# A change to a kernel

A Trainium2 kernel in raw Bass. Each change is traced through the code before it is run; then its result is given, and at the end why.

## The inputs

From the reference program:

~~~python
D_MODEL = 1024
BATCH = 1
SEQ = 1024
DEPTH = 1
MIX_WIDTH = D_MODEL
ATT_WIDTH = MIX_WIDTH // 2
POOL_WIDTH = MIX_WIDTH - ATT_WIDTH
HEAD_DIM = 64
N_Q_HEADS = ATT_WIDTH // HEAD_DIM
N_KV_HEADS = 2
Q_PER_KV = N_Q_HEADS // N_KV_HEADS
KV_WIDTH = N_KV_HEADS * HEAD_DIM
Q_BLOCK = 128
GRID_W = 64
AXIS_ROPE_DIM = HEAD_DIM // 2
ROPE_THETA = 10000.0
POOL_WINDOWS = (2, 4, 8, 16)
N_POOL_GROUPS = len(POOL_WINDOWS)
POOL_GROUP_DIM = POOL_WIDTH // N_POOL_GROUPS
IN_PROJ_WIDTH = ATT_WIDTH + 2 * KV_WIDTH + POOL_WIDTH
D_FF = 2816
CONV_W = 3
N_MOD = 6
EPS = 1e-6
CTX_LEN = 256
W_CONV = 512
W_FNO = 512
N_FGROUPS = 4
N_HEADS = 8
W_ATTN = N_HEADS * HEAD_DIM
WIN_H = 8
WIN_W = 16
Q_BLOCK_W = 16
K_BLOCK_W = 2 * WIN_W
N_BRANCH = 3
NEG_INF = -1e30
D_IN = 4 * W_CONV + 2 * W_FNO + 4 * W_ATTN + N_BRANCH * D_MODEL
KV_LO = 4 * W_CONV + 2 * W_FNO + W_ATTN
KV_HI = KV_LO + 2 * W_ATTN
_drawn_inputs = setup_inputs
def setup_inputs(seed=0):
    out = dict(first_inputs(seed))
    for name, value in second_inputs(seed + 1).items():
        if name != "x":
            out[name + "_2"] = value
    return out
def setup_inputs(seed=0):
    import zlib
    import numpy as np
    out = dict(_drawn_inputs(seed))
    spreads = {}
    factors = {'b_ada': 5.099,
     'norm1_g': 8.0,
     'q_norm_g': 8.0,
     'k_norm_g': 8.0,
     'pool_scale': 2.876,
     'norm2_g': 8.0,
     'conv_b': 8.0,
     'ctx_2': 6.136,
     'c_ctx_2': 2.859,
     'norm_g_2': 3.98,
     'b_ada_2': 8.0,
     'b_in_2': 8.0,
     'b_conv_2': 64.0,
     'rpb_2': 200.0}
    for name, (base, spread) in spreads.items():
        noise = np.random.default_rng([zlib.crc32(name.encode()), seed]).standard_normal(out[name].shape)
        drawn = base * np.exp(spread * noise) if base else spread * noise
        out[name] = __import__('jax').numpy.asarray(drawn.astype(out[name].dtype))
    for name, factor in factors.items():
        out[name] = (out[name] * factor).astype(out[name].dtype)
    return out
~~~

## The kernel

This version passes the check below. Parts that the changes do not touch are left out, as marked.

~~~python
import math
from contextlib import ExitStack, contextmanager
import numpy as np
import concourse.bass as bass
from concourse import mybir
F32 = mybir.dt.float32
F32R = mybir.dt.float32r
ACT = mybir.ActivationFunctionType
ALU = mybir.AluOpType
AX = mybir.AxisListType
P = 128
D = 1024
T = 1024
KD = D // P
TT = T // P
HALF = 512
HD = 64
NQ, NKV = 8, 2
# ... lines 19 to 21 left out
POOL_W = (2, 4, 8, 16)
# ... lines 23 to 26 left out
NLOC = 12 * KW
NB = GRID // QW
EPS = 1e-6
NEG = -1e30
FEW = 16
KCS = [min(max(n * QW - 8, 0), GRID - KW) for n in range(NB)]
KIND = [0, 1, 1, 2]
SCALE = HD ** -0.5
NKEY = NLOC + CTX
# ... lines 36 to 41 stand in the diff
IN_ORDER = ("k", "v", "p0", "q0", "p1", "m0", "q1", "p2", "m1", "q2", "p3", "m2", "q3", "m3")
MIX_AT = [IN_ORDER.index(f"m{g}") for g in range(4)]
POOL_AT = [IN_ORDER.index(f"p{g}") for g in range(4)]
TURN_AT = [IN_ORDER.index(name) for name in ("k", "q0", "q1", "q2", "q3")]
MIXES, POOLS = {n: g for g, n in enumerate(MIX_AT)}, {n: g for g, n in enumerate(POOL_AT)}
TURNS = {n: m for m, n in enumerate(TURN_AT)}
ADA_LATE, ADA_FFN, PER_CHUNK = list(range(24, 40)), [*range(40, 48), *range(60, 72)], 5
ADA2_AT = {0: 3, 1: 3, 3: 3, 6: 3}
N_UP, N_DOWN = [], []
# ... lines 51 to 60 left out
N_GA = N_A + 16
N_OUT2 = N_GA + 16
# ... lines 63 to 76 left out
        self.eng, self.sem, self.done, self.before = eng, sem, 0, 0
# ... lines 78 to 84 left out
        first = self.done
# ... lines 86 to 89 left out
        self.before, self.done = 0, first + count * each
def build(nc, A, out):
    ctx = ExitStack()
    with ctx:
# ... lines 94 to 96 left out
        def sem(name):
            return ctx.enter_context(nc.semaphore(name))
        XT = at("XT", 0, [P, KD, T])
        QN = at("QN", 0, [P, 4, T])
        KN = at("KN", 16, [P, T])
        VN = at("VN", 20, [P, T])
# ... lines 103 to 106 left out
        QST = [at(f"QST{s}", 24 + 4 * s, [P, NQ, P], F32R) for s in range(2)]
        HH = at("HH", 32, [P, KD, T], F32R)
        HL = at("HL", 64, [P, KD, T], F32R)
        SQ = [at(f"SQ{s}", 64 + 4 * s, [P, T]) for s in range(2)]
        PTH = at("PTH", 32, [P, TT, 4, P], F32R)
        PTL = at("PTL", 48, [P, TT, 4, P], F32R)
        EX = [at(f"EX{s}", kb, [P, T]) for s, kb in enumerate((64, 68, 16, 20))]
        VTOK = at("VTOK", 72, [P, TT, NKV, P], F32R)
# ... lines 115 to 121 left out
        SQS = at("SQS", 72, [P, T])
# ... lines 123 to 131 left out
        PAD = 8
# ... lines 133 to 137 left out
        SQC = at("SQC", 120, [P, KD, CTX])
# ... lines 139 to 154 left out
        VW = at("VW", 20, [P, 8, P])
# ... lines 156 to 167 left out
        XT2 = at("XT2", 32, [P, KD, T])
# ... lines 169 to 175 left out
        WH = [at(f"WH{s}", 168 + 4 * s, [P, KD, P], F32R) for s in range(2)]
        WL = [at(f"WL{s}", 176 + 4 * s, [P, KD, P], F32R) for s in range(2)]
        EV = [at(f"EV{s}", 184 + 4 * s, [P, T]) for s in range(2)]
        CV = [at(f"CV{s}", 192 + 4 * s, [P, T]) for s in range(2)]
        XN = (CV[0], CV[1], EV[0])
# ... lines 181 to 185 left out
        MOD1 = at("MOD1", small, [P, 48])
        MOD2 = at("MOD2", small + 0.1875, [P, 24, 2])
        A1 = at("A1", small + 0.375, [P, KD])
        A2 = at("A2", small + 0.40625, [P, KD])
        A3 = at("A3", small + 0.4375, [P, KD, 2])
        SD = at("SD", small + 0.59375, [P, TT])
        RS = at("RS", small + 0.625, [P, TT])
# ... lines 193 to 197 left out
        MX = at("MX", small + 1.40625, [P, 8])
        NBI = at("NBI", small + 1.4375, [P, 8])
        SUM = at("SUM", small + 1.46875, [P, 8])
# ... lines 201 to 203 left out
        def vec(name, j=0, w=1):
            c = VCOL[name] + j
            return VEC[:, c:c + w] if isinstance(j, int) else VEC[:, bass.ds(c, w)]
        def con(name, w, j=0):
            return CON[:, CCOL[name] + j:CCOL[name] + j + w]
        ident, one, eps, zero = con("ident", P), con("one", 1), con("eps", 1), con("zero", 1)
        acc = ctx.enter_context(nc.psum_tensor("acc", [P, 2, T], F32))
        turn = ctx.enter_context(nc.psum_tensor("turn", [P, T], F32))
        bank6 = ctx.enter_context(nc.psum_tensor("bank6", [P, HALF], F32))
        bank7 = ctx.enter_context(nc.psum_tensor("bank7", [P, HALF], F32))
        turns = [turn[:, 0:HALF], turn[:, HALF:], bank7[:, :]]
        consts_in, x_in, rope_in = sem("consts_in"), [sem(f"x_in{k}") for k in range(KD)], sem("rope_in")
# ... lines 216 to 221 left out
        w_hi, w_split = sem("w_hi"), sem("w_split")
        acc_done, acc_read, post_done = sem("acc_done"), sem("acc_read"), sem("post_done")
        act_step, dve_step, pool_step = sem("act_step"), sem("dve_step"), sem("pool_step")
        sq_ready, sq_used = sem("sq_ready"), sem("sq_used")
# ... lines 226 to 231 stand in the diff
            sem("ksd_ready"), sem("qsd_ready"), sem("pooled"), sem("plh_ready"), sem("pll_ready"))
        mixh_ready = sem("mixh_ready")
        khi_ready, klo_ready, kst_act, kst_dve = sem("khi_ready"), sem("klo_ready"), sem("kst_act"), sem("kst_dve")
# ... lines 235 to 259 left out
        out_ready, out_sent = sem("out_ready"), sem("out_sent")
# ... lines 261 to 269 left out
        def _(sp):
# ... lines 271 to 340 left out
            for g, gk in enumerate(GROUPS):
# ... lines 342 to 357 left out
                if g == 2:
                    sp.wait_ge(acc_done, N_UP[2])
# ... lines 360 to 364 left out
                name, first = ("w8", w8) if gk == KD else ("w6", 0)
                with sp.Fori(0, 4) as it:
                    for s in range(2):
                        load_w(it * 2 + (N_DOWN[g] + s), s, name, it * 2 + (first + s), gk)
                if gk == KD:
                    w8 += KD
            for s in range(2):
                load_w(N_ATT2 + s, s, "w8", w8 + s, KD)
# ... lines 373 to 379 stand in the diff
                load_w(N_ATT2 + 2 + s, s, "w8", w8 + 2 + s, KD)
            with sp.Fori(1, 4) as it:
                for s in range(2):
                    load_w(it * 4 + (N_ATT2 + s), s, "w8", it * 4 + (w8 + s), KD)
                for j in range(2):
                    src = A["bias"][bass.ds(it * 2 + j, 1), :, :, :].rearrange("a p k n -> (a p) k n")
# ... lines 386 to 413 left out
            for s in range(2):
                load_w(N_OUT2 + s, s, "w8", w8 + s, KD)
            sp.wait_ge(acc_done, N_OUT2 - 1)
            sp.dma_start(XT2[:, :, :], out.rearrange("k p t -> p k t")).then_inc(x_back, 16)
# ... lines 418 to 427 stand in the diff
            def split_w(n, slot, k, first=False):
                pool.wait_ge(w_in[slot], (n - slot) * 8 + 16)
                if not first:
                    pool.wait_ge(acc_done, n - 1)
                f, h = WF[slot][:, :, :].rearrange("p k n -> p (k n)"), WH[slot][:, :, :].rearrange("p k n -> p (k n)")
                pool.tensor_tensor(h[:, 0:FEW], f[:, 0:FEW], zero.to_broadcast([P, FEW]), ALU.add).then_inc(w_hi, 1)
                pool.tensor_scalar(h[:, FEW:k * P], f[:, FEW:k * P], 1.0, 1.0, ALU.mult, ALU.mult).then_inc(w_hi, 1)
                pool.wait_ge(w_hi, n * 2 + 2)
                pool.tensor_tensor(WL[slot][:, 0:k, :], WF[slot][:, 0:k, :], WH[slot][:, 0:k, :].bitcast(F32),
                                   ALU.subtract).then_inc(w_split, 1)
# ... lines 438 to 516 left out
        def _(pe):
            def context_gemm(context, slot, k_n=KD):
                for k in range(k_n):
                    for w, x in ((WH, HCH), (WH, HCL), (WL, HCH)):
                        pe.matmul(context[:, 0:CTX], w[slot][:, k, :], x[:, k, :],
                                  start=(k == 0 and w is WH and x is HCH), stop=(k == k_n - 1 and w is WL))
            def first_pair(n, q, context=None):
                pe.wait_ge(w_split, n + 2)
                if n >= 2:
                    pe.wait_ge(acc_read, n)
                if context is not None:
                    context_gemm(context, 0)
                def products(k, s, w, x):
                    for c in range(2):
                        mm = pe.matmul(acc[:, s, HALF * c:HALF * c + HALF], w[s][:, k, :], x[:, k, HALF * c:HALF * c + HALF],
                                       start=(k == 0 and w is WH and x is HH), stop=(k == KD - 1 and x is HL))
                    return mm
                for k in range(KD - 1):
                    pe.wait_ge(hh_ready, q * KD + k + 1)
                    for s in range(2):
                        products(k, s, WH, HH)
                        products(k, s, WL, HH)
                    pe.wait_ge(hl_ready, q * KD + k + 1)
                    for s in range(2):
                        products(k, s, WH, HL)
                pe.wait_ge(hh_ready, q * KD + KD)
                pe.wait_ge(hl_ready, q * KD + KD)
                for s in range(2):
# ... lines 545 to 550 stand in the diff
                    pe.wait_ge(acc_read, n - 1)
                if context is not None:
                    context_gemm(context, slot, k_n)
                for k in range(k_n):
                    if k == k_n - 1 and last_chunk is not None:
                        pe.wait_ge(post_done, last_chunk)
                    for w, x in ((WH, hi), (WH, lo), (WL, hi)):
                        for c in range(2):
                            last = pe.matmul(acc[:, slot, HALF * c:HALF * c + HALF], w[slot][:, k, :],
# ... lines 560 to 573 stand in the diff
            stats(0, SQ1[:, 0, :])
            spread_rs(0)
            def rotate(m):
                n = TURN_AT[m]
                pe.wait_ge(sqh_ready, m + 1)
                if m == 0:
                    for c in range(2):
                        mm = pe.matmul(turn[:, HALF * c:HALF * c + HALF], con("headmean", P),
                                       CV[n % 2][:, HALF * c:HALF * c + HALF], start=True, stop=True)
                    mm.then_inc(kms_done, 1)
                    pe.wait_ge(ksd_ready, 1)
                else:
                    for t in range(TT):
                        mm = pe.matmul(bank6[:, 64 + t * NQ + 2 * (m - 1):64 + t * NQ + 2 * m],
# ... lines 588 to 591 left out
                for c in range(2):
                    mm = pe.matmul(turn[:, HALF * c:HALF * c + HALF], con("rot", P), EV[n % 2][:, HALF * c:HALF * c + HALF],
# ... lines 594 to 597 left out
            for n in range(2, N_OUT1):
                if n in MIXES:
# ... lines 600 to 603 left out
                    for w, x in ((WH, PLH), (WH, PLL), (WL, PLH)):
                        for c in range(2):
                            mm = pe.matmul(acc[:, n % 2, HALF * c:HALF * c + HALF], w[n % 2][:, 0, :],
# ... lines 607 to 621 left out
            def scores(it, u):
# ... lines 623 to 628 left out
                for ks in (KSH, KSL):
                    for c in range(2):
                        mm = pe.matmul(acc[:, u % 2, HALF * c:HALF * c + HALF], QST[s][:, h, :],
                                       ks[:, h // 4, HALF * c:HALF * c + HALF], start=(ks is KSH), stop=(ks is KSL))
                mm.then_inc(scores_done, 1)
            def attend(it, last):
                for u in range(16):
# ... lines 636 to 639 left out
                    for h in range(2):
                        q = 2 * u + h
                        pe.wait_ge(ptl_ready, now + (h if q >= 2 else h + 1))
                        for k in range(4 * h, 4 * h + 4):
                            mm = pe.transpose(turns[q % 3][:, P * (k % 4):P * (k % 4) + P], EX[u % 4][:, P * k:P * k + P], ident)
                        mm.then_inc(pt_done, 1)
                    if u % 2 == 1:
# ... lines 647 to 651 left out
                        for k in range(TT):
                            if k % 4 == 0:
                                pe.wait_ge(ptl_ready, now + (2 + k // 4 + 1))
                            for x in (PTH, PTL):
                                mm = pe.matmul(bank6[:, P * c:P * c + 2 * P], VTOK[:, k, b % 2, :], x[:, k, c:c + 2, :],
                                               start=(k == 0 and x is PTH), stop=(k == TT - 1 and x is PTL))
                        mm.then_inc(pv_done, 1)
            pe.matmul(bank6[0:1, 0:1], one, one, start=True, stop=True).then_inc(pv_done, 2)
            for u in range(3):
                scores(0, u)
            with pe.Fori(0, 3) as it:
# ... lines 663 to 665 left out
            pe.wait_ge(ml_ready, 9)
            pe.wait_ge(mh_ready, 8)
            pe.wait_ge(exp_done, 64)
# ... lines 669 to 684 stand in the diff
                if g == 2:
                    pe.wait_ge(csq_ready, 1)
                    for t in range(2):
                        for k in range(KD):
                            mm = pe.matmul(bank6[:, 16 + t:17 + t], SQC[:, k, P * t:P * t + P], one,
                                           start=(k == 0), stop=(k == KD - 1))
                    mm.then_inc(cstat_done, 1)
                with pe.Fori(1, gk) as it:
                    for s in range(2):
                        gemm(it * 2 + (N_UP[g] + s), s, HH, HL)
                if g == 2:
                    pe.wait_ge(crs_ready, 1)
                    for t in range(2):
                        mm = pe.matmul(turn[:, P * t:P * t + P], RC2[:, t:t + 1].to_broadcast([P, P]), ident,
                                       start=True, stop=True)
                    mm.then_inc(crb_done, 1)
# ... lines 701 to 707 stand in the diff
                    pe.wait_ge(exp2_done, u0)
                    pe.wait_ge(o2_ready, u0)
# ... lines 710 to 722 stand in the diff
                    for c in range(c0, c1):
                        mm = pe.transpose(turn[:, P * (c - c0):P * (c - c0) + P], VT2[:, P * c:P * c + P], ident)
                    mm.then_inc(vt2_done, 1)
# ... lines 726 to 730 left out
                def scores(u):
                    j, half, c = u // 8, u // 4 % 2, u % NB
                    a = acc[:, u % 2, :]
                    if u < 2:
                        pe.wait_ge(acc_read, n + 4)
                        pe.wait_ge(q2_split, pair * 2 + 2)
# ... lines 737 to 746 left out
                def turn_probs(u):
# ... lines 748 to 750 left out
                    for h, ks in enumerate(PARTS):
                        if u > 0:
                            pe.wait_ge(pt2_ready, 2 * u0 + (2 * u + h - 1))
                        for k in ks:
                            mm = pe.transpose(turn[:, part_col(k):part_col(k) + P], EX2[u % 3][:, P * k:P * k + P], ident)
                        mm.then_inc(pt2_done, 1)
                def values(u):
                    half, c = u // 4 % 2, u % NB
# ... lines 759 to 782 left out
            COS_T, SIN_T = DFT[:, 0:4 * HALF], DFT[:, 4 * HALF:8 * HALF]
# ... lines 784 to 794 left out
            def tokens(it):
# ... lines 796 to 799 left out
                for t in range(4):
                    mm = pe.matmul(bank6[:, :], VW[:, 4 + t, :], SIN_T[:, HALF * t:HALF * t + HALF], start=(t == 0), stop=(t == 3))
# ... lines 802 to 812 left out
            def gates(n0, hi, lo, sem_, value):
                with pe.Fori(0, KD) as it:
                    gemm(it * 2 + n0, 0, HH, HL)
                    pe.wait_ge(sem_, value)
                    gemm(it * 2 + (n0 + 1), 1, hi, lo, 4)
            gates(N_GF, BRH, BRL, post_done, N_GF)
            gates(N_GC, CBH, CBL, cbl_ready, 1)
            with pe.Fori(0, 8) as it:
                for s in range(2):
                    gemm(it * 2 + (N_A + s), s, HH, HL)
# ... lines 823 to 829 stand in the diff
            def evac_wait(n):
                act.wait_ge(acc_done, n + 1)
# ... lines 832 to 847 stand in the diff
            act.wait_ge(consts_in, 32)
            act.wait_ge(cond_in, 16)
            act.activation(C1A[:, :], C1A[:, :], ACT.Silu).then_inc(cond_ready, 1)
            root(0)
            modulate(0, lambda k: MOD1[:, k:k + 1])
# ... lines 853 to 855 left out
            def pool_first(g):
                act.wait_ge(pooled, g + 1)
                if g > 0:
                    act.wait_ge(acc_done, MIX_AT[g - 1] + 1)
                act.activation(PLH[:, :], UP[:, PAD:PAD + T], ACT.Copy).then_inc(plh_ready, 1)
            for n in range(N_OUT1):
                evac_wait(n)
                src, slot = acc[:, n % 2, :], n % 2
# ... lines 864 to 912 left out
            def exponents(it, u):
                act.wait_ge(nb_ready, it * 16 + (u + 1))
                act.activation(EX[u % 4][:, :], acc[:, u % 2, :], ACT.Exp, bias=NBI[:, u % 2:u % 2 + 1],
                               scale=-1.0, accum_out=SUM[:, u % 2:u % 2 + 1]).then_inc(exp_done, 1)
# ... lines 917 to 937 left out
            def other_parts(it, b):
                act.wait_ge(pv_done, it * 8 + (2 * b + 4))
                act.wait_ge(o_ready, it * 4 + (b + 1))
                act.activation(OTMP[0:64, :], bank6[64:128, :], ACT.Copy).then_inc(otmp_ready, 1)
# ... lines 942 to 949 left out
            with act.Fori(0, 3) as it:
                attend(it, False)
            attend(3, True)
# ... lines 953 to 965 stand in the diff
            def gated_chunk(g, it):
                f0 = sum(GROUPS[:g])
                for s in range(2):
                    n = it * 2 + (N_UP[g] + s)
                    evac_wait(n)
                    if s == 0:
                        act.wait_ge(post_done, n)
                    act.activation(EV[s][:, :], acc[:, s, :], ACT.Copy).then_inc(act_step, 1)
                    f = it + (f0 + FC * s)
                    act.activation(CV[s][:, :], acc[:, s, :], ACT.Identity, bias=vec("conv_b", f), scale=vec("conv_w", f + 44)
                                   ).then_inc(acc_read, 1)
# ... lines 977 to 980 left out
            for g, gk in enumerate(GROUPS):
                if g == 2:
                    act.wait_ge(cx_in, 16)
                    act.activation(SQC[:, :, :], CX[:, :, :], ACT.Square).then_inc(csq_ready, 1)
                gated_chunk(g, 0)
                if g == 2:
                    act.wait_ge(cstat_done, 1)
                    act.activation(SD2[:, :], bank6[:, 16:18], ACT.Sqrt, bias=eps, scale=1.0 / D).then_inc(csd_ready, 1)
                with act.Fori(1, gk) as it:
                    gated_chunk(g, it)
                if g == 2:
                    act.wait_ge(cxn_ready, 1)
                    for k in range(KD):
                        act.activation(CX[:, k, :], CX[:, k, :], ACT.Identity, bias=MOD2[:, k, 1:2], scale=A3[:, k, 1:2]
                                       ).then_inc(ch_ready, 1)
                    act.wait_ge(ch_ready, KD)
# ... lines 997 to 1004 stand in the diff
                n, u0 = it * 4 + N_ATT2, it * 16
                act.wait_ge(acc_done, n + 1)
                v = acc[:, 0, :].rearrange("p (r c) -> p r c", c=GRID)
                for b in range(NB):
                    dst = VT2[:, HALF * b:HALF * b + HALF].rearrange("p (r c) -> p r c", c=KW)
                    act.activation(dst, v[:, :, KCS[b]:KCS[b] + KW], ACT.Identity, bias=b_in(it + 32))
                act.activation(VT2[:, NB * HALF:], bank7[:, 0:CTX], ACT.Identity, bias=b_in(it + 32)).then_inc(acc_read, 1)
# ... lines 1012 to 1088 left out
            def gates(n0, b0, last=False):
                with act.Fori(0, KD) as it:
# ... lines 1091 to 1094 left out
                    act.activation(EV[1][:, :], acc[:, 1, :], ACT.Copy).then_inc(acc_read, 1)
# ... lines 1096 to 1100 left out
            with act.Fori(0, 4) as it:
                n = it * 4 + N_A
                for j, (s, b0, fn) in enumerate(((0, 0, ACT.Identity), (1, 8, ACT.Identity), (0, 4, ACT.Identity),
                                                 (1, 12, ACT.Silu))):
                    evac_wait(n + j)
                    act.activation(EV[s][:, :], acc[:, s, :], fn, bias=b_in(it + b0)).then_inc(acc_read, 1)
                act.wait_ge(y_ready, it + 10)
# ... lines 1108 to 1123 stand in the diff
                dve.scalar_tensor_tensor(out=XN[k % 3][:, :], in0=XT[:, k, :], scalar=scale, in1=turn[:, :],
                                         op0=ALU.mult, op1=ALU.mult).then_inc(xn_ready, 1)
            def normed_second(q, k, shift):
# ... lines 1127 to 1139 stand in the diff
            for k in range(1, KD):
                dve.wait_ge(sq_ready, k + 1)
                ins = dve.tensor_tensor(SQ1[:, 0, :], SQ1[:, 0, :], SQ1[:, k, :], ALU.add)
                if k < KD - 1:
                    link(ins)
            ins.then_inc(sq_summed, 1)
            dve.tensor_copy(MX[:, 5:6], eps).then_inc(sq_used, KD)
# ... lines 1147 to 1276 left out
            def attend(it, last):
                for u in range(16):
# ... lines 1279 to 1284 left out
                    for h in range(2):
                        dve.wait_ge(pth_ready, it * 32 + (2 * u + h + 1))
                        dve.tensor_tensor(PTL[:, 4 * h:4 * h + 4, u % 4, :],
                                          turns[(2 * u + h) % 3].rearrange("p (k q) -> p k q", q=P),
                                          PTH[:, 4 * h:4 * h + 4, u % 4, :].bitcast(F32), ALU.subtract).then_inc(ptl_ready, 1)
# ... lines 1290 to 1299 left out
                attend(it, False)
            attend(3, True)
            link(dve.tensor_copy(MX[:, 6:7], eps))
# ... lines 1303 to 1309 stand in the diff
                            dve.wait_ge(arrivals[2 * it + s], 32)
                        dve.wait_ge(acc_done, it * 2 + (n0 + s + 1))
                        x = stream[:, 2 * it + s, :] if isinstance(it, int) else stream[:, bass.ds(it * 2 + s, 1), :]
                        dve.scalar_tensor_tensor(out=x, in0=acc[:, s, :], scalar=gate(it * 2 + s), in1=x,
                                                 op0=ALU.mult, op1=ALU.add).then_inc(acc_read, 1)
# ... lines 1315 to 1354 stand in the diff
                return dve.scalar_tensor_tensor(out=CV[s][:, 0:T - 1], in0=EV[s][:, 1:T], scalar=vec("conv_w", f + 88),
                                                in1=CV[s][:, 0:T - 1], op0=ALU.mult, op1=ALU.add)
            def gated_chunk(g, it):
                f0 = sum(GROUPS[:g])
                n = it * 2 + N_UP[g]
                dve.wait_ge(acc_read, n + 1)
                shifted(0, it + f0).then_inc(gated, 1)
                dve.wait_ge(acc_read, n + 2)
# ... lines 1363 to 1365 left out
                dve.tensor_tensor(CV[0][:, :], EV[0][:, :], CV[1][:, :], ALU.mult).then_inc(gated, 1)
# ... lines 1367 to 1380 left out
                link(dve.tensor_tensor(MOD1[:, 40:48], MOD1[:, 40:48], vec("b_ada", 40, 8), ALU.add))
# ... lines 1382 to 1387 left out
            for g, gk in enumerate(GROUPS):
# ... lines 1389 to 1395 left out
                if g == 2:
                    dve.wait_ge(csd_ready, 1)
                    dve.reciprocal(RC2[:, :], SD2[:, :]).then_inc(crs_ready, 1)
# ... lines 1399 to 1401 left out
                if g == 2:
                    dve.wait_ge(crb_done, 1)
                    dve.tensor_tensor(CX[:, :, :], CX[:, :, :], turn[:, 0:CTX].unsqueeze(1).to_broadcast([P, KD, CTX]), ALU.mult
# ... lines 1405 to 1413 stand in the diff
                    j, half, c, a = u // 8, u // 4 % 2, u % NB, acc[:, u % 2, :]
                    if u % 8 == 0:
                        dve.wait_ge(bias_in[j], it * 16 + 16)
                    dve.wait_ge(scores2_done, u0 + (u + 1))
                    link(dve.tensor_tensor(a[:, P:P + NLOC], a[:, P:P + NLOC], BIAS[j][:, 3 * half + KIND[c], :], ALU.subtract))
                    dve.tensor_reduce(NBI[:, u % 2:u % 2 + 1], a[:, P:P + NKEY], AX.X, ALU.min).then_inc(nb2_ready, 1)
                def invert_sums(u):
                    dve.wait_ge(exp2_done, u0 + (u + 1))
                    dve.reciprocal(RC[:, u % 2:u % 2 + 1], SUM[:, u % 2:u % 2 + 1]).then_inc(rc_ready, 1)
                def gather(u):
                    j, half, c = u // 8, u // 4 % 2, u % NB
                    if u == 0:
                        dve.wait_ge(acc_read, n + 4)
# ... lines 1427 to 1441 left out
                for j in range(2):
                    src = K2[HD * j:HD * j + HD, :]
                    for b in range(2):
                        rows, hi = slice(HD * b, HD * b + HD), slice(HD * j, HD * j + HD)
                        dve.tensor_tensor(K2L[rows, j, 0:T], src[:, 0:T], K2H[hi, j, :].bitcast(F32), ALU.subtract)
                        ins = dve.tensor_tensor(K2L[rows, j, T:], src[:, T:], KC2H[hi, j, :].bitcast(F32), ALU.subtract)
# ... lines 1448 to 1510 left out
            with steps.loop(4, 5) as it:
# ... lines 1512 to 1522 left out
                dve.wait_ge(acc_read, n + 3)
                link(dve.tensor_tensor(CV[0][:, :], CV[0][:, :], EV[0][:, :], ALU.mult))
                dve.tensor_copy(MX[:, 6:7], eps).then_inc(post_done, 1)
                dve.wait_ge(acc_read, n + 4)
                dve.tensor_tensor(CV[0][:, :], CV[0][:, :], EV[1][:, :], ALU.mult).then_inc(y_ready, 1)
                dve.wait_ge(brh_ready, it + 5)
                steps.did(dve.tensor_tensor(BRL[:, bass.ds(it, 1), :], CV[0][:, :], BRH[:, bass.ds(it, 1), :].bitcast(F32),
                                            ALU.subtract))
                steps.settle()
                dve.tensor_copy(MX[:, 6:7], eps).then_inc(post_done, 1)
# ... lines 1533 to 1544 stand in the diff
def cols_of(v):
    return np.asarray(v).reshape(-1, P).T
def layout(x):
    f = {k: np.asarray(v) for k, v in x.items()}
    vec = {
        "b_ada": cols_of(f["b_ada"]), "norm1_g": cols_of(f["norm1_g"]), "pool_scale": cols_of(f["pool_scale"]),
# ... lines 1551 to 1559 left out
    stream = [tin[[place[name] for name in IN_ORDER if name in place]], tiles_of(f["w_out"][0])]
# ... lines 1561 to 1605 left out
    bias = np.full((NQ, P, 6, NLOC), NEG, np.float32)
    for half in range(2):
# ... lines 1608 to 1643 left out
~~~

## The check

Each version is built for the chip and then run in the instruction-level simulator with its race detector on. The run must end, and the outputs must be finite and agree with the reference within bounds. A version can fail by a data race, a semaphore race, a deadlock, NaN or inf, wrong values, a read of memory that it has not written, or a refusal by the build. The simulator fills memory that was never written with NaN and refuses most reads of bytes that still belong to an earlier tile.

## Change 1, to the kernel above

~~~diff
--- before.py
+++ after.py
@@ -36,6 +36,13 @@
 NCH = 4 * NB + 2
 NDFT = 2 * 4 * HALF + 2 * P + HALF
 PARTS = ((0, 1, 2), (3, 4))
+HALVES = (slice(0, HALF), slice(HALF, T))
+def norm_step(q, h):
+    return 1 if q == 0 else 2 * q + h
+def chunk_base(q):
+    return 0 if q == 0 else KD + 2 * KD * (q - 1)
+def square_base(q):
+    return 0 if q == 0 else KD + (KD - 1) * (q - 1)
 def part_col(k):
     return P * k if k < 3 else HALF + P * (k - 3)
 N_IN, N_OUT1 = 0, 14
@@ -226,6 +233,7 @@
         sd_ready, rs_ready, rb_done = sem("sd_ready"), sem("rs_ready"), sem("rb_done")
         xn_ready, hh_ready, hl_ready = sem("xn_ready"), sem("hh_ready"), sem("hl_ready")
         sq_summed, stat_done = sem("sq_summed"), sem("stat_done")
+        half_done, half_added, half_squared = sem("half_done"), sem("half_added"), sem("half_squared")
         mods_ready = sem("mods_ready")
         sqh_ready, qstat_done, rot_done, kms_done = sem("sqh_ready"), sem("qstat_done"), sem("rot_done"), sem("kms_done")
         ksd_ready, qsd_ready, pooled, plh_ready, pll_ready = (
@@ -373,7 +381,7 @@
             sp.wait_ge(post_done, N_ATT2)
             sp.dma_start(out.rearrange("k p t -> p k t"), XT[:, :, :]).then_inc(x_saved, 16)
             sp.wait_ge(x_saved, 16)
-            sp.wait_ge(xn_ready, 3 * KD)
+            sp.wait_ge(xn_ready, chunk_base(3))
             for j in range(2):
                 sp.dma_start(BIAS[j][:, :, :], A["bias"][j]).then_inc(bias_in[j], 16)
             for s in range(2):
@@ -418,10 +426,11 @@
             with sp.Fori(1, 4) as it:
                 for s in range(2):
                     load_w(it * 2 + (N_OUT2 + s), s, "w8", it * 2 + (w8 + s), KD)
-            for k in range(KD):
-                sp.wait_ge(out_ready, k + 1)
-                sp.dma_start(out[k], XT2[:, k, :]).then_inc(out_sent, 16)
-            sp.wait_ge(out_sent, 16 * KD)
+            for h, half in enumerate(HALVES):
+                for k in range(KD):
+                    sp.wait_ge(out_ready, h * KD + k + 1)
+                    sp.dma_start(out[k][:, half], XT2[:, k, half]).then_inc(out_sent, 16)
+            sp.wait_ge(out_sent, 32 * KD)
         @block.gpsimd
         def _(pool):
             steps = Steps(pool, pool_step)
@@ -545,6 +554,57 @@
                     products(KD - 1, s, WH, HH)
                     products(KD - 1, s, WL, HH)
                     products(KD - 1, s, WH, HL).then_inc(acc_done, 1)
+            def halves_pair(n, q, context=None):
+                pe.wait_ge(w_split, n + 1)
+                pe.wait_ge(acc_read, n - 1)
+                if context is not None:
+                    context_gemm(context, 0)
+                def products(k, s, h, w, x):
+                    return pe.matmul(acc[:, s, HALVES[h]], w[s][:, k, :], x[:, k, HALVES[h]],
+                                     start=(k == 0 and w is WH and x is HH), stop=(k == KD - 1 and x is HL))
+                def chunk(k, h, tiles):
+                    pe.wait_ge(hh_ready, chunk_base(q) + h * KD + k + 1)
+                    for s in tiles:
+                        products(k, s, h, WH, HH)
+                        products(k, s, h, WL, HH)
+                    pe.wait_ge(hl_ready, chunk_base(q) + h * KD + k + 1)
+                    for s in tiles:
+                        mm = products(k, s, h, WH, HL)
+                        if h == 1 and k == KD - 1:
+                            mm.then_inc(acc_done, 1)
+                chunk(0, 0, (0,))
+                stats(q, SQS, 1)
+                chunk(1, 0, (0,))
+                pe.wait_ge(w_split, n + 2)
+                pe.wait_ge(half_added, 2 * q - 1)
+                chunk(0, 0, (1,))
+                chunk(1, 0, (1,))
+                chunk(2, 0, (0, 1))
+                chunk(3, 0, (0, 1))
+                spread_rs(q, 1)
+                for k in range(4, KD):
+                    chunk(k, 0, (0, 1))
+                pe.wait_ge(acc_read, n)
+                for k in range(KD):
+                    chunk(k, 1, (0, 1))
+            def gemm_by_halves(n, slot, hi, lo, k_n, q):
+                pe.wait_ge(w_split, n + 1)
+                pe.wait_ge(acc_read, n - 1)
+                for h in range(2):
+                    for k in range(k_n):
+                        for w, x in ((WH, hi), (WH, lo), (WL, hi)):
+                            mm = pe.matmul(acc[:, slot, HALVES[h]], w[slot][:, k, :], x[:, k, HALVES[h]],
+                                           start=(k == 0 and w is WH and x is hi), stop=(k == k_n - 1 and w is WL))
+                        if h == 1 and k == 3:
+                            stats(q, SQS, 0)
+                        if h == 1 and k == 5:
+                            spread_rs(q, 0)
+                    if h == 0:
+                        mm.then_inc(half_done, 1)
+                    elif k_n > 6:
+                        mm.then_inc(acc_done, 1)
+                    else:
+                        pe.matmul(bank6[0:1, 32:33], one, one, start=True, stop=True).then_inc(acc_done, 1)
             def gemm(n, slot, hi, lo, k_n=KD, context=None, last_chunk=None):
                 pe.wait_ge(w_split, n + 1)
                 if not isinstance(n, int) or n >= 2:
@@ -560,14 +620,16 @@
                                              x[:, k, HALF * c:HALF * c + HALF],
                                              start=(k == 0 and w is WH and x is hi), stop=(k == k_n - 1 and w is WL))
                 last.then_inc(acc_done, 1)
-            def stats(q, sums):
-                pe.wait_ge(sq_summed, q + 1)
-                for t in range(TT):
+            def token_tiles(h):
+                return range(TT) if h is None else range(4 * h, 4 * h + 4)
+            def stats(q, sums, h=None):
+                pe.wait_ge(sq_summed, norm_step(q, h))
+                for t in token_tiles(h):
                     mm = pe.matmul(bank6[:, t:t + 1], sums[:, P * t:P * t + P], one, start=True, stop=True)
                 mm.then_inc(stat_done, 1)
-            def spread_rs(q, nt=TT):
-                pe.wait_ge(rs_ready, q + 1)
-                for t in range(nt):
+            def spread_rs(q, h=None):
+                pe.wait_ge(rs_ready, norm_step(q, h))
+                for t in token_tiles(h):
                     mm = pe.transpose(turn[:, P * t:P * t + P], RS[:, t:t + 1].to_broadcast([P, P]), ident)
                 mm.then_inc(rb_done, 1)
             pe.wait_ge(consts_in, 32)
@@ -669,16 +731,16 @@
             def residual_tiles(q, n0, hi, lo, k_n, with_stats, last_chunk=None):
                 for s in range(2):
                     gemm(n0 + s, s, hi, lo, k_n, last_chunk=last_chunk if s == 0 else None)
-                with pe.Fori(1, 4) as it:
+                with pe.Fori(1, 3 if with_stats else 4) as it:
                     for s in range(2):
                         gemm(it * 2 + (n0 + s), s, hi, lo, k_n)
                 if with_stats:
-                    stats(q, SQS)
+                    gemm(n0 + 6, 0, hi, lo, k_n)
+                    gemm_by_halves(n0 + 7, 1, hi, lo, k_n, q)
             residual_tiles(1, N_OUT1, MH, ML, KD, True)
-            spread_rs(1)
             for g, gk in enumerate(GROUPS):
                 if g == 0:
-                    first_pair(N_UP[0], 1)
+                    halves_pair(N_UP[0], 1)
                 else:
                     gemm(N_UP[g], 0, HH, HL)
                     gemm(N_UP[g] + 1, 1, HH, HL)
@@ -701,7 +763,6 @@
                 pe.wait_ge(post_done, N_UP[g] + 2 * gk - 2)
                 residual_tiles(2, N_DOWN[g], GH, GL, gk, g == 2, last_chunk=N_UP[g] + 2 * gk)
             pe.wait_ge(cxn_ready, 1)
-            spread_rs(2)
             def att_pair(n, pair, first):
                 u0 = pair * 16
                 if not first:
@@ -710,13 +771,13 @@
                 else:
                     pe.wait_ge(hcl_ready, 1)
                 if first:
-                    first_pair(n, 2, context=bank7)
+                    halves_pair(n, 2, context=bank7)
                 else:
                     gemm(n, 0, HH, HL, context=bank7)
                     gemm(n + 1, 1, HH, HL)
                 pe.wait_ge(acc_read, n + 1)
                 if first:
-                    pe.wait_ge(xn_ready, 3 * KD)
+                    pe.wait_ge(xn_ready, chunk_base(3))
                 def turn_values(b, c0, c1):
                     if b > 0:
                         pe.wait_ge(vtok2_ready, pair * 3 + b)
@@ -823,7 +884,8 @@
             gates(N_GA, BRH, BRL, post_done, N_GA)
             pe.wait_ge(post_done, N_OUT2 - 2)
             residual_tiles(3, N_OUT2, SH, SL, KD, True, last_chunk=N_OUT2)
-            spread_rs(3)
+            stats(3, SQS, 1)
+            spread_rs(3, 1)
         @block.scalar
         def _(act):
             steps = Steps(act, act_step)
@@ -832,16 +894,30 @@
                 if not isinstance(n, int) or n >= 2:
                     act.wait_ge(post_done, n - 1)
             def square(q, k, slot, src):
-                if not isinstance(k, int) or q * KD + k >= 2:
-                    act.wait_ge(sq_used, q * KD + k - 1)
+                act.wait_ge(sq_used, square_base(q) + k - 1)
                 act.activation(SQ[slot][:, :], src, ACT.Square).then_inc(sq_ready, 1)
-            def root(q, nt=TT):
-                act.wait_ge(stat_done, q + 1)
-                act.activation(SD[:, 0:nt], bank6[:, 0:nt], ACT.Sqrt, bias=eps, scale=1.0 / D).then_inc(sd_ready, 1)
+            def square_half(q, h, stream):
+                act.wait_ge(half_added, 2 * (q - 1) + h + 1)
+                act.wait_ge(sq_used, square_base(q) + KD - 2)
+                act.activation(SQ[1][:, HALVES[h]], stream[:, KD - 1, HALVES[h]], ACT.Square).then_inc(half_squared, 1)
+            def root(q, h=None):
+                tiles = slice(0, TT) if h is None else slice(4 * h, 4 * h + 4)
+                act.wait_ge(stat_done, norm_step(q, h))
+                act.activation(SD[:, tiles], bank6[:, tiles], ACT.Sqrt, bias=eps, scale=1.0 / D).then_inc(sd_ready, 1)
             def modulate(q, shift):
                 for k in range(KD):
                     act.wait_ge(xn_ready, q * KD + k + 1)
                     act.activation(HH[:, k, :], XN[k % 3][:, :], ACT.Identity, bias=shift(k)).then_inc(hh_ready, 1)
+            def modulate_by_halves(q, shift):
+                for h in range(2):
+                    for k in range(KD):
+                        act.wait_ge(xn_ready, chunk_base(q) + h * KD + k + 1)
+                        act.activation(HH[:, k, HALVES[h]], XN[k % 3][:, HALVES[h]], ACT.Identity, bias=shift(k)
+                                       ).then_inc(hh_ready, 1)
+                        if h == 0 and k == 0:
+                            square_half(q, 1, XT)
+                        if h == 0 and k == 2:
+                            root(q, 1)
             for k in range(KD):
                 act.wait_ge(x_in[k], 16)
                 act.activation(SQ1[:, k, :], XT[:, k, :], ACT.Square).then_inc(sq_ready, 1)
@@ -953,13 +1029,16 @@
             act.wait_ge(ml_ready, 9)
             def squares(q, n0, stream=XT):
                 act.activation(SUM[:, 7:8], eps, ACT.Sqrt)
-                with act.Fori(0, 4) as it:
+                with act.Fori(0, 3) as it:
                     for s in range(2):
                         act.wait_ge(acc_read, it * 2 + (n0 + s + 1))
                         square(q, it * 2 + s, s, stream[:, bass.ds(it * 2 + s, 1), :])
+                act.wait_ge(acc_read, n0 + 7)
+                square(q, 6, 0, stream[:, 6, :])
+                square_half(q, 0, stream)
+                root(q, 0)
             squares(1, N_OUT1)
-            root(1)
-            modulate(1, lambda k: MOD1[:, 24 + k:25 + k])
+            modulate_by_halves(1, lambda k: MOD1[:, 24 + k:25 + k])
             act.wait_ge(cond_in, 112)
             for c in (C1D, *C2D):
                 act.activation(c[:, :], c[:, :], ACT.Silu).then_inc(cond_ready, 1)
@@ -997,8 +1076,7 @@
                     act.activation(HCH[:, :, :], CX[:, :, :], ACT.Copy).then_inc(hch_ready, 1)
                 if g == 2:
                     squares(2, N_DOWN[g])
-            root(2)
-            modulate(2, lambda k: MOD2[:, k, 0:1])
+            modulate_by_halves(2, lambda k: MOD2[:, k, 0:1])
             def b_in(j):
                 return vec("b_in_2", j)
             with act.Fori(0, 4) as it:
@@ -1108,16 +1186,18 @@
                 act.activation(BRH[:, bass.ds(it, 1), :], CV[0][:, :], ACT.Copy).then_inc(brh_ready, 1)
             gates(N_GA, 40, last=True)
             squares(3, N_OUT2, XT2)
-            root(3)
+            square_half(3, 1, XT2)
+            root(3, 1)
         @block.vector
         def _(dve):
             steps = Steps(dve, dve_step)
             def link(ins):
                 steps.did(ins)
                 steps.settle()
-            def invert(q, nt=TT):
-                dve.wait_ge(sd_ready, q + 1)
-                dve.reciprocal(RS[:, 0:nt], SD[:, 0:nt]).then_inc(rs_ready, 1)
+            def invert(q, h=None):
+                tiles = slice(0, TT) if h is None else slice(4 * h, 4 * h + 4)
+                dve.wait_ge(sd_ready, norm_step(q, h))
+                dve.reciprocal(RS[:, tiles], SD[:, tiles]).then_inc(rs_ready, 1)
             def normed_chunk(q, k, scale):
                 if k >= 3:
                     dve.wait_ge(hl_ready, q * KD + k - 2)
@@ -1127,13 +1207,41 @@
                 dve.wait_ge(hh_ready, q * KD + k + 1)
                 dve.scalar_tensor_tensor(out=HL[:, k, :], in0=XN[k % 3][:, :], scalar=shift, in1=HH[:, k, :].bitcast(F32),
                                          op0=ALU.add, op1=ALU.subtract).then_inc(hl_ready, 1)
-            def normed(q, scale, shift):
-                dve.wait_ge(rb_done, q + 1)
-                for k in range(KD):
-                    normed_chunk(q, k, scale(k))
-                    if k > 0:
-                        normed_second(q, k - 1, shift(k - 1))
-                normed_second(q, KD - 1, shift(KD - 1))
+            def add_half(q, h, gate, stream):
+                x = stream[:, KD - 1, HALVES[h]]
+                dve.scalar_tensor_tensor(out=x, in0=acc[:, 1, HALVES[h]], scalar=gate(KD - 1), in1=x, op0=ALU.mult, op1=ALU.add
+                                         ).then_inc(half_added, 1)
+            def sum_half(q, h):
+                dve.wait_ge(half_squared, 2 * (q - 1) + h + 1)
+                dve.tensor_tensor(SQS[:, HALVES[h]], SQS[:, HALVES[h]], SQ[1][:, HALVES[h]], ALU.add).then_inc(sq_summed, 1)
+            def second_half_sums(q, n, gate, stream):
+                dve.wait_ge(acc_done, n + 1)
+                add_half(q, 1, gate, stream)
+            def normed_by_halves(q, n, gate, scale, shift):
+                def first(h, k):
+                    if k >= 3:
+                        dve.wait_ge(hl_ready, chunk_base(q) + h * KD + k - 2)
+                    dve.scalar_tensor_tensor(out=XN[k % 3][:, HALVES[h]], in0=XT[:, k, HALVES[h]], scalar=scale(k),
+                                             in1=turn[:, HALVES[h]], op0=ALU.mult, op1=ALU.mult).then_inc(xn_ready, 1)
+                def second(h, k):
+                    dve.wait_ge(hh_ready, chunk_base(q) + h * KD + k + 1)
+                    dve.scalar_tensor_tensor(out=HL[:, k, HALVES[h]], in0=XN[k % 3][:, HALVES[h]], scalar=shift(k),
+                                             in1=HH[:, k, HALVES[h]].bitcast(F32), op0=ALU.add, op1=ALU.subtract
+                                             ).then_inc(hl_ready, 1)
+                for h in range(2):
+                    dve.wait_ge(rb_done, norm_step(q, h))
+                    for k in range(KD):
+                        first(h, k)
+                        if h == 0 and k == 0:
+                            second_half_sums(q, n, gate, XT)
+                        if k > 0:
+                            second(h, k - 1)
+                        if h == 0 and k == 1:
+                            sum_half(q, 1)
+                        if h == 0 and k == 3:
+                            invert(q, 1)
+                    second(h, KD - 1)
+                dve.tensor_copy(MX[:, 3:4], eps).then_inc(post_done, KD)
             def modulation(w, cond, out):
                 ins = dve.scalar_tensor_tensor(out=w, in0=w, scalar=1.0, in1=cond[:, :], op0=ALU.mult, op1=ALU.mult, accum_out=out)
                 ins.then_inc(ada_used, 1)
@@ -1303,7 +1411,7 @@
             link(dve.tensor_tensor(MOD1[:, 16:24], MOD1[:, 16:24], vec("b_ada", 16, 8), ALU.add))
             link(dve.tensor_scalar(BQ8[:, 0:4], vec("b_in_2", 24, 4), -SCALE, None, ALU.mult))
             dve.tensor_copy(MX[:, 6:7], eps).then_inc(mods_ready, 1)
-            def residual_tiles(n0, gate, q=None, arrivals=None, stream=XT):
+            def residual_tiles(n0, gate, q=None, arrivals=None, stream=XT, before_last=None):
                 def pair(it):
                     for s in range(2):
                         if arrivals:
@@ -1315,40 +1423,60 @@
                         if q is not None and not (isinstance(it, int) and it == 0 and s == 0):
                             sum_squares(it * 2 + (s - 1), 1 - s)
                 def sum_squares(k, slot):
-                    dve.wait_ge(sq_ready, k + (q * KD + 1))
+                    dve.wait_ge(sq_ready, k + (square_base(q) + 1))
                     if isinstance(k, int) and k == 0:
                         ins = dve.tensor_copy(SQS[:, :], SQ[slot][:, :])
                     else:
-                        dve.wait_ge(sq_used, k + q * KD)
+                        dve.wait_ge(sq_used, k + square_base(q))
                         ins = dve.tensor_tensor(SQS[:, :], SQS[:, :], SQ[slot][:, :], ALU.add)
                     ins.then_inc(sq_used, 1)
-                    return ins
+                def last_pair():
+                    if arrivals:
+                        dve.wait_ge(arrivals[KD - 2], 32)
+                        dve.wait_ge(arrivals[KD - 1], 32)
+                    dve.wait_ge(acc_done, n0 + KD - 1)
+                    x = stream[:, KD - 2, :]
+                    dve.scalar_tensor_tensor(out=x, in0=acc[:, 0, :], scalar=gate(KD - 2), in1=x, op0=ALU.mult, op1=ALU.add
+                                             ).then_inc(acc_read, 1)
+                    sum_squares(KD - 3, 1)
+                    sum_squares(KD - 2, 0)
+                    dve.wait_ge(sq_used, square_base(q) + KD - 1)
+                    if before_last:
+                        before_last()
+                    dve.wait_ge(half_done, q)
+                    add_half(q, 0, gate, stream)
+                    sum_half(q, 0)
+                    invert(q, 0)
                 if arrivals:
                     for it in range(4):
                         dve.wait_ge(ada4_in[it % 2], 16 * (it // 2 + 1))
                         for b in range(4):
                             i = ADA_LATE[4 * it + b]
                             modulation(ADA4[it % 2][:, b, :], C1B, MOD1[:, i:i + 1])
-                        pair(it)
+                        if it < 3:
+                            pair(it)
                 else:
                     pair(0)
-                    with dve.Fori(1, 4) as it:
+                    with dve.Fori(1, 4 if q is None else 3) as it:
                         pair(it)
                 if q is not None:
-                    sum_squares(KD - 1, 1)
-                    dve.wait_ge(sq_used, q * KD + KD)
-                    dve.tensor_copy(MX[:, 4:5], eps).then_inc(sq_summed, 1)
-                dve.wait_ge(acc_read, n0 + KD)
-                dve.tensor_copy(MX[:, 3:4], eps).then_inc(post_done, KD)
+                    last_pair()
+                else:
+                    dve.wait_ge(acc_read, n0 + KD)
+                    dve.tensor_copy(MX[:, 3:4], eps).then_inc(post_done, KD)
             def column_of(tile, k):
                 return tile[:, k:k + 1] if isinstance(k, int) else tile[:, bass.ds(k, 1)]
-            residual_tiles(N_OUT1, lambda k: column_of(MOD1, k + 16), 1, x_in)
-            link(dve.tensor_copy(MX[:, 6:7], eps))
-            link(dve.tensor_tensor(MOD1[:, 24:40], MOD1[:, 24:40], vec("b_ada", 24, 16), ALU.add))
-            link(dve.scalar_tensor_tensor(out=A2[:, :], in0=MOD1[:, 32:40], scalar=1.0, in1=vec("norm2_g", 0, KD), op0=ALU.add,
-                                          op1=ALU.mult))
-            invert(1)
-            normed(1, lambda k: A2[:, k:k + 1], lambda k: MOD1[:, 24 + k:25 + k])
+            def second_norm_vectors():
+                link(dve.tensor_copy(MX[:, 6:7], eps))
+                link(dve.tensor_tensor(MOD1[:, 24:40], MOD1[:, 24:40], vec("b_ada", 24, 16), ALU.add))
+                link(dve.scalar_tensor_tensor(out=A2[:, :], in0=MOD1[:, 32:40], scalar=1.0, in1=vec("norm2_g", 0, KD),
+                                              op0=ALU.add, op1=ALU.mult))
+            def first_gate(k):
+                return column_of(MOD1, k + 16)
+            def ffn_gate(k):
+                return column_of(MOD1, k + 40)
+            residual_tiles(N_OUT1, first_gate, 1, x_in, before_last=second_norm_vectors)
+            normed_by_halves(1, N_OUT1 + KD - 1, first_gate, lambda k: A2[:, k:k + 1], lambda k: MOD1[:, 24 + k:25 + k])
             def shifted(s, f):
                 link(dve.scalar_tensor_tensor(out=CV[s][:, 1:T], in0=EV[s][:, 0:T - 1], scalar=vec("conv_w", f), in1=CV[s][:, 1:T],
                                               op0=ALU.mult, op1=ALU.add))
@@ -1405,9 +1533,8 @@
                                       ).then_inc(cxn_ready, 1)
                     dve.wait_ge(hch_ready, 1)
                     dve.tensor_tensor(HCL[:, :, :], CX[:, :, :], HCH[:, :, :].bitcast(F32), ALU.subtract).then_inc(hcl_ready, 1)
-                residual_tiles(N_DOWN[g], lambda k: column_of(MOD1, k + 40), 2 if g == 2 else None)
-            invert(2)
-            normed(2, lambda k: A3[:, k, 0:1], lambda k: MOD2[:, k, 0:1])
+                residual_tiles(N_DOWN[g], ffn_gate, 2 if g == 2 else None)
+            normed_by_halves(2, N_DOWN[2] + KD - 1, ffn_gate, lambda k: A3[:, k, 0:1], lambda k: MOD2[:, k, 0:1])
             with steps.loop(4, 16) as it:
                 n, u0 = it * 4 + N_ATT2, it * 16
                 def largest(u):
@@ -1533,12 +1660,20 @@
                 dve.wait_ge(post_done, n + 4)
             gates(N_GA, last=True)
             dve.wait_ge(x_back, 16)
-            residual_tiles(N_OUT2, lambda k: column_of(MOD2[:, :, 0], k + 16), 3, stream=XT2)
-            invert(3)
-            dve.wait_ge(rb_done, 4)
-            for k in range(KD):
-                dve.scalar_tensor_tensor(out=XT2[:, k, :], in0=XT2[:, k, :], scalar=vec("final_g_2", k), in1=turn[:, :],
-                                         op0=ALU.mult, op1=ALU.mult).then_inc(out_ready, 1)
+            def last_gate(k):
+                return column_of(MOD2[:, :, 0], k + 16)
+            residual_tiles(N_OUT2, last_gate, 3, stream=XT2)
+            for h, half in enumerate(HALVES):
+                dve.wait_ge(rb_done, norm_step(3, h))
+                for k in range(KD):
+                    dve.scalar_tensor_tensor(out=XT2[:, k, half], in0=XT2[:, k, half], scalar=vec("final_g_2", k),
+                                             in1=turn[:, half], op0=ALU.mult, op1=ALU.mult).then_inc(out_ready, 1)
+                    if h == 0 and k == 0:
+                        second_half_sums(3, N_OUT2 + KD - 1, last_gate, XT2)
+                    if h == 0 and k == 2:
+                        sum_half(3, 1)
+                    if h == 0 and k == 6:
+                        invert(3, 1)
 def tiles_of(w):
     i, o = w.shape
     return np.ascontiguousarray(w.reshape(i // P, P, o // P, P).transpose(2, 1, 0, 3)).reshape(o // P, P, -1)
~~~

### Trace

1. Hunks in order.
- Constants: `HALVES`, `norm_step` (q=0: 1; otherwise 2q+h), `chunk_base` (0, 8, 24, 40), `square_base` (0, 8, 15, 22).
- Semaphores: `half_done`, `half_added`, `half_squared`.
- SP: the bias load waits on `xn_ready` at `chunk_base(3)`; the output goes out in 16 half-row DMAs.
- PE: `halves_pair` and `gemm_by_halves`, on `acc`, `turn`, `bank6` and, as the context at q=2, `bank7`; `stats` and `spread_rs` take a half; `residual_tiles` ends with `gemm_by_halves`; `att_pair` uses `halves_pair`; the tail adds a second half.
- ACT: `square` loses a guard; `square_half`, `root(q, h)`, `modulate_by_halves` and a shorter `squares`.
- DVE: `invert(q, h)`, `add_half`, `sum_half`, `second_half_sums`, `normed_by_halves`, `last_pair`, `second_norm_vectors`; the final loop is by halves.

2. PSUM placement. `acc` is [P, 2, T] in F32, so slot 1 covers two 2 KiB banks, one per half. `gemm_by_halves` fills half 0, increments `half_done`, then writes half 1. `add_half(q, 0)` follows `dve.wait_ge(half_done, q)` and reads `acc[:, 1, HALVES[0]]`, a different bank from the one PE now writes. The PSUM page says different banks do not collide. `turn` splits the same way: `spread_rs(q, 1)` writes its second bank while DVE reads its first. No collision here.

3. Square counts for q=1. `sq_used` is 8 after the first norm. ACT squares k=0..6 and waits 8+k-1. At k=6 that is 13, reached when k=4 (same slot 0) has been summed. `last_pair` runs `sum_squares(5, 1)`, needing `sq_ready` 5+9=14, which is 8 plus six squares, then `sum_squares(6, 0)`, needing 15. After it `sq_used` is 15 = `square_base(1) + 7`. `square_half(1, 0)` needs 14, so SQ[1] has been released by k=5. Base 15 for q=2 agrees. These counts balance.

4. Do `HL` writes destroy the sums? `HL` starts at 64 KB with 4 KB per chunk, so HL[0] is SQ0, HL[1] is SQ1 and HL[2] is SQS. Half 0 of HL[1] overwrites the first 2 KB of SQ1, already consumed by `sum_half(q, 0)`. Half 0 of HL[2] overwrites the first half of SQS, whose reader `stats(q, SQS, 0)` precedes `stat_done`, `sd_ready`, `rs_ready` and `rb_done`, on which `normed_by_halves` waits. The second halves stay intact until h=1, which waits for `rb_done` at 3, after `stats(q, SQS, 1)`. The aliasing is respected.

5. Waits around half 0, q=1, with n0 = N_OUT1 = 14 and last tile 21. PE at tile 21 waits `acc_read` ≥ 20, produces `half_done` 1, and pauses in half 1 after k=3 for `sq_summed` 1. DVE has `add_half` then `sum_half(1, 0)`; ACT has `square_half(1, 0)` between them. `root(1, 0)` waits `stat_done` 2, and `invert(1, 0)` waits `sd_ready` 2. Those thresholds come from `norm_step(1, 0) = 2`, with one increment already made at q=0. Then `sq_summed` must also be read as `norm_step` = 2: the q=0 increment plus this one, so the "1" above should be 2. `spread_rs(1, 0)` waits `rs_ready` 2, met by `invert`. Tile 21 finishes and `acc_done` becomes 22. No cycle so far.

6. Now `acc_read`, which formerly rose once per tile. Tiles 14..19 go through `pair`, whose line ends in `.then_inc(acc_read, 1)`, giving 20. Tile 20 goes through `last_pair`, also `.then_inc(acc_read, 1)`, giving 21. Tile 21 is read by `add_half(1, 0)` and `add_half(1, 1)`, and both end in `.then_inc(half_added, 1)`. Who raises `acc_read` to 22? `second_half_sums` holds only `dve.wait_ge(acc_done, n + 1)` and `add_half(q, 1, gate, stream)`. `sum_half` raises `sq_summed`, `invert` raises `rs_ready`, the end of `normed_by_halves` raises `post_done` by KD. On ACT, `square_half` raises `half_squared`, `root` raises `sd_ready`, `modulate_by_halves` raises `hh_ready`. None raises `acc_read`.

7. Is 22 demanded? The old `first_pair` waited `acc_read` ≥ n, and the old DVE code ended with `dve.wait_ge(acc_read, n0 + KD)`, 14+8=22, met by eight increments. The new `halves_pair(N_UP[0], 1)` first waits `acc_read` ≥ n-1, then before half 1 `pe.wait_ge(acc_read, n)`. The definition of `N_UP` is left out, but tiles are numbered consecutively: eight output tiles from 14 give 22, and DVE is passed `N_OUT1 + KD - 1` as the tile before. So PE needs 22 and 21 is available.

8. Could the count be one ahead on entry? ACT's `act.wait_ge(acc_read, it * 2 + (n0 + s + 1))` guards the square of the stream tile just updated; with a surplus it would read the tile before its update. The passing code therefore enters at exactly 14. Could a later evacuation supply the missing unit? The next increments are ACT's `gated_chunk(0, 0)` lines, behind `evac_wait(n)`, that is `acc_done` ≥ 23. In `halves_pair` that increment occurs only under `if h == 1 and k == KD - 1`, after the blocked wait.

9. Run to the stop. PE runs `chunk(0, 0, (0,))`, `stats(1, SQS, 1)`, `chunk(1, 0, (0,))`. It waits `half_added` ≥ 1 (met), finishes slot 1's first chunks, `spread_rs(1, 1)` and half 0 chunks 4..7. DVE reaches `rb_done` 3, and with ACT completes h=1 of HH and HL without further help from PE, raises `post_done`, then waits in `gated_chunk` for `acc_read` ≥ n+1. ACT waits for `acc_done` ≥ 23. PE waits for `acc_read` ≥ 22. SP and GpSimd weight work hangs on `acc_done`, and no printed line there raises `acc_read`. All wait for ever.

10. Remaining places, briefly. The same shortage would recur at q=2, in `halves_pair(n, 2, context=bank7)`; q=3 has no later tile. The output DMAs wait `out_ready` h*8+k+1 and `out_sent` 32*8=256 = 16 DMAs × 16, consistent. `gemm_by_halves` with k_n of 6 or less closes `acc_done` with a dummy matmul to bank6 column 32 after `rs_ready`, hence after ACT's read of that bank. The new DVE operands are fp32 and each reads one PSUM tensor, which the PSUM page allows.

11. Weighing: no earlier race shows on the printed path, and the missing `acc_read` increment for the last residual tile blocks PE on every schedule in the first `halves_pair`. The forecast is a deadlock in the second norm, with PE held at `pe.wait_ge(acc_read, n)`.

Verdict before the run: it deadlocks (chance of passing: 4 in 100).

### Result

The version deadlocked.

~~~text
DeadlockException: Deadlock detected!
simulate(): machine quiescent with 11 timeline(s) still parked — deadlock:
  Core 0: ACT waits for PE, PE waits for ACT.
  The program has branches, so an instruction said to be still to come may never run.
  Core 0: ACT is stuck at I-8167 (EventSemaphore, just before kernel.py:1052): acc_done (Sem132) is 22 and must be >= 23. PE I-3833 (Matmult, kernel.py:563) would add 1, but comes 47 instructions after I-3771, where PE is stuck; 51 more instructions would add to it.
  Core 0: PE is stuck at I-3771 (EventSemaphore, just before kernel.py:563): acc_read (Sem133) is 21 and must be >= 22. ACT I-8169 (Activation, kernel.py:1054) would add 1, but comes 2 instructions after I-8167, where ACT is stuck; 47 more instructions would add to it.
  Core 0: DVE is stuck at I-10088 (TensorScalarPtr, kernel.py:1481): acc_read (Sem133) is 21 and must be >= 23. ACT I-8169 (Activation, kernel.py:1054) would add 1, but comes 2 instructions after I-8167, where ACT is stuck; 47 more instructions would
~~~

## Trying a fix

Step 6 found it: `acc_read` is 21 where PE needs 22, before `ACT I-8169`; ACT needs `acc_done` 23, DVE `acc_read` 23; the DVE line is cut. `second_half_sums` can supply the missing increment after its read, serving q=1 and step 10's q=2.

~~~diff
--- before.py
+++ after.py
@@ -1218,4 +1218,6 @@
                 dve.wait_ge(acc_done, n + 1)
                 add_half(q, 1, gate, stream)
+                dve.wait_ge(half_added, 2 * q)
+                dve.tensor_copy(MX[:, 4:5], eps).then_inc(acc_read, 1)
             def normed_by_halves(q, n, gate, scale, shift):
                 def first(h, k):
~~~

The wait on `half_added` at 2q proves both halves of the last tile read, so `acc_read` reaches 22 only when slot 1 is free, and PE can start half 1. The same holds at q=2; at q=3 the extra unit meets no printed wait. The increment follows DVE's earlier ones, so waits for 21 stay ordered. The copy reuses a column that the change stopped using. The remaining risk is a left-out wait or a buffer that the earlier half-0 writes overlap. Chance of passing: 82 in 100.

The patched version passed the check.

The pass bears out step 6: the count is complete at q = 1 and q = 2, and the run ends with agreeing outputs; the patched version was not run on a chip. The patch cures the fault and keeps the change's halves. It adds one wait: DVE waits for its own second add before it goes on to `first(0, 1)`. At q = 3 the extra unit serves no printed wait. No printed line needs the same mend.

## Why change 1 failed

The rule comes from the code: each tile that a later wait counts must raise `acc_read` once, because those waits compare against a running count of tiles. Before the change, the eighth tile update in `pair` raised it, and PE's wait in `first_pair` protected slot 1 in both halves.

A chip would hang too, since the printed lines that would raise that semaphore next come after the waits at which ACT and DVE are stuck, and ACT waits for PE; the Trainium skill's page on debugging hangs names unsatisfiable waits as a usual cause.

The trace in hindsight. The forecast was right. Step 6 decided it, by asking which line raises `acc_read` for the last tile; steps 7 and 9 gave PE's shortage and the waits of ACT and DVE, as the message prints.

Step 10 is false in "each reads one PSUM tensor": `sum_half` and `second` read none; only `add_half`, the tile update in `last_pair` and the scaling operations read `acc` or `turn`. Its "operands are fp32" is loose as well: `second` writes `HL`, which is declared F32R. The verdict does not rest on it.

Step 7 took the value of `N_UP[0]` from consecutive numbering and step 8 took an entry count of 14, with the defining lines left out; the message's counts bear both out. Step 9's word on SP and GpSimd covered printed lines only. The recurrence at q = 2 was not reached in the failing version; the patched version does not have it.

To carry over. When a change moves a tile's read-out, whole or in pieces, to a new semaphore, count the old semaphore's increments across the tile and compare them with every later wait on the running count, including waits that the change itself adds.
